# A change to a kernel

A Trainium2 kernel in raw Bass. Each change is traced through the code before it is run; then its result is given, and at the end why.

## The inputs

From the reference program:

~~~python
D_MODEL = 1024
BATCH = 1
SEQ = 512
DEPTH = 1
RET_HEADS = 4
RET_QK_DIM = 128
RET_V_DIM = 256
RET_CHUNK = 128
RET_QK_WIDTH = RET_HEADS * RET_QK_DIM
RET_V_WIDTH = RET_HEADS * RET_V_DIM
ROPE_BASE = 10000.0
SGU_GROUPS = 4
SGU_GROUP_DIM = 256
SGU_CHUNK = 128
SGU_WIDTH = SGU_GROUPS * SGU_GROUP_DIM
IN_WIDTHS = (RET_QK_WIDTH, RET_QK_WIDTH, RET_V_WIDTH, RET_V_WIDTH, SGU_WIDTH, SGU_WIDTH, D_MODEL, D_MODEL)
IN_WIDTH = 7168
IN_SPLITS = (512, 1024, 2048, 3072, 4096, 5120, 6144)
PEER_HEADS = 8
PEER_N_KEYS = 128
PEER_N_EXPERTS = PEER_N_KEYS * PEER_N_KEYS
PEER_KEY_DIM = 256
PEER_HALF = PEER_KEY_DIM // 2
PEER_TOPK = 16
PEER_TOKEN_BLOCK = 128
N_MOD = 6
EPS = 1e-6
_first_inputs = first_inputs
_narrow_inputs = first_inputs
DEPTH_2 = 2
CTX_LEN = 256
GRID_W = 64
BLOCK = 128
WINDOW = 128
NEG_INF = -1e30
H_A = 8
HKV_A = 2
G_A = H_A // HKV_A
HD_A = 64
SCALE_A = HD_A ** -0.5
H_B = 8
Q_LORA = 384
KV_LORA = 256
NOPE_B = 64
ROPE_B = 32
V_B = 64
W_C = 512
def setup_inputs(seed=0):
    out = dict(first_inputs(seed))
    for name, value in second_inputs(seed + 1).items():
        if name != "x":
            out[name + "_2"] = value
    return out
def setup_inputs(seed=0):
    import zlib
    import numpy as np
    out = dict(_drawn_inputs(seed))
    spreads = {}
    factors = {'c_2': 2.751,
     'ctx_2': 42.282,
     'c_ctx_2': 41.87,
     'b_mod_2': 8.0,
     'g_pre_2': 8.0,
     'g_post_2': 8.0,
     'sink_2': 8.0,
     'g_qa_2': 64.0,
     'w_qb_2': 37.139,
     'g_kva_2': 64.0,
     'w_kvb_2': 36.604,
     'conv_w_2': 2.753}
    for name, (base, spread) in spreads.items():
        noise = np.random.default_rng([zlib.crc32(name.encode()), seed]).standard_normal(out[name].shape)
        drawn = base * np.exp(spread * noise) if base else spread * noise
        out[name] = jnp.asarray(drawn.astype(out[name].dtype))
    for name, factor in factors.items():
        out[name] = (out[name] * factor).astype(out[name].dtype)
    return out
~~~

## The kernel

This version passes the check below. Parts that the changes do not touch are left out, as marked.

~~~python
import numpy as np
import concourse.bass as bass
from concourse import mybir
from contextlib import ExitStack
P = 128
D = 1024
T = 512
C = 256
A = T + C
KD = D // P
TX, TA = T // P, A // P
EPS = 1e-6
RET_H, RET_DK, RET_DV = 4, 128, 256
PH, PK, NK = 8, 16, 128
# ... lines 15 to 24 left out
RING = 8
QUAD, QUADS = 32, 4
SPREAD = (1, 2, 3, 0)
SLOTS = 4
# ... lines 29 to 41 left out
ROWS = 4
# ... lines 43 to 56 left out
NC = NC1 + NC2
# ... lines 58 to 80 left out
class Plan:
    def __init__(self):
        self.jobs, self.by_key, self.ranks = [], {}, {"A": 0, "V": 0}
        self.chunks, self.free, self.chunk_at = [], [], {}
        self.splits, self.split_at, self.split_of, self.limit, self.look = [], {}, {}, np.inf, LOOK
        self.summing, self.mods, self.in_bank = {}, [None] * MODS0, {}
    def chunk(self, key, what, split=True):
        n = len(self.chunks)
        self.chunk_at[key] = n
        self.chunks.append(what)
        self.free.append(None)
        if split:
            self.split_at[key] = self.split_of[n] = len(self.splits)
            self.splits.append(n)
    def mod(self, count=1):
        for _ in range(min(count, MODS - len(self.mods))):
            self.mods.append(len(self.chunks))
            self.chunk(("mod", len(self.mods) - 1), ("mod", len(self.mods) - 1), False)
    def job(self, key, owner, frees=(), bank=None):
        j = Job()
        j.key, j.owner, j.fill, j.rank = key, owner, len(self.jobs), self.ranks[owner]
        j.bank = j.fill % RING if bank is None else bank
        j.before = self.in_bank.get(j.bank)
        self.in_bank[j.bank] = j
        j.split = min(len(self.splits) - 1 + self.look, self.limit)
        self.ranks[owner] += 1
        self.jobs.append(j)
        assert key not in self.by_key
        self.by_key[key] = j
        for c in frees:
            self.free[self.chunk_at[c]] = j.fill + 1
    def summed(self, key):
        self.summing[self.chunk_at[key]] = len(self.summing) + 1
# ... lines 114 to 124 left out
def make_plan():
    p = Plan()
    def lin(key, what, owner, n, cols=("x",)):
        for f in range(n):
# ... lines 129 to 144 stand in the diff
    p.limit = -1
    p.job(("norm1",), "A", bank=0)
    p.job(("vectors", 0), "A", bank=1)
    for g, b in zip(SPREAD, (5, 6, 7, 0)):
        p.job(("norm1", "to", g), "V" if g in SPREAD[2:] else "A", bank=b)
    p.job(("folded", 0), "V", bank=3)
# ... lines 151 to 154 left out
    p.chunk(("qk", 0), ("w_in", 0, 0))
    p.chunk(("qk", 1), ("w_in", 0, 1))
    for f in range(10):
        if f < 8:
            if f >= 2:
                p.chunk(("qk", f), ("w_in", 0, f))
                p.mod()
# ... lines 162 to 168 stand in the diff
        if h:
            for e in range(2):
# ... lines 171 to 177 stand in the diff
            p.chunk((name, f), ("w_in", at, f))
            if name == "u" or f >= 6:
                p.mod()
            p.job((name, f, "x"), "A", [(name, f)])
            if name == "g_ret" and f == 1:
                for h in range(RET_H):
# ... lines 184 to 186 left out
    for gate, at, name in (("gate_a", 5120, "ret_out"), ("gate_b", 6144, "sgu_out")):
# ... lines 188 to 229 left out
    for l in range(LAYERS):
# ... lines 231 to 344 left out
        def merge(b):
# ... lines 346 to 350 left out
            for f in range(8):
# ... lines 352 to 355 left out
                for c in xc:
                    last = f % 2 == 1 and c == xc[-1]
# ... lines 358 to 425 left out
class Counts:
    def __init__(self, eng, plan):
        self.eng, self.plan = eng, plan
        self.made, self.taken, self.last = {}, {}, None
# ... lines 430 to 432 left out
    def inc(self, sem):
        self.made[sem.name] = self.made.get(sem.name, 0) + 1
        self.last = sem
        return 1
    def own(self):
        return self.last, self.at(self.last, self.made[self.last.name])
    def next(self, sem, n=1):
        self.taken[sem.name] = self.taken.get(sem.name, 0) + n
        return self.at(sem, self.taken[sem.name])
    def filling(self, filled, key):
        return self.at(filled, self.plan.by_key[key].fill + 1)
    def reading(self, sem, key):
# ... lines 445 to 453 stand in the diff
    f32r = mybir.dt.float32r
    x_dram = nc.dram_tensor("x_kept", [P, KD, A], f32, kind="Internal").ap()
    rows_dram = nc.dram_tensor("rows_kept", [P, TX, D], f32, kind="Internal").ap()
    gates_dram = nc.dram_tensor("gates_by_expert", [NK // KPT, P, NTB, KPT * TB], f32, kind="Internal").ap()
    ge_dram = nc.dram_tensor("gelu_by_expert", [NK, P, TN], f32, kind="Internal").ap()
    xt_dram = nc.dram_tensor("x_between", [P, KD, T], f32, kind="Internal").ap()
    ctx = ExitStack()
    with ctx:
        def sb(name, shape, dt=f32):
            return ctx.enter_context(nc.sbuf_tensor(name, shape, dt))
        vec = sb("vec", [P, NVEC])
        consts = {n: sb(n, [P, w]) for n, w in CONSTS}
        ones = sb("ones", [P, P])
        epsc, epsq = sb("epsc", [P, 1]), sb("epsq", [P, 1])
        epsx = sb("epsx", [P, 1])
        mod = sb("mod", [P, 96, 3])
# ... lines 470 to 479 left out
        inv = sb("inv", [P, TA, 8])
# ... lines 481 to 486 left out
        def place(name, at, *dims, dt=f32):
            assert at + int(np.prod(dims)) <= POOL, name
            return nc.alloc_sbuf_tensor_at(name, [P, *dims], dt, offset=pool0 + 4 * at)
        WR = place("WR", 0, SLOTS, KD, P)
        WH, WL = place("WH", 4096, SLOTS, KD, P, dt=f32r), place("WL", 8192, SLOTS, KD, P, dt=f32r)
        X0 = 12288
        bank = [ctx.enter_context(nc.psum_tensor(f"bank{b}", [P, 512], f32)) for b in range(RING)]
        def sem(name):
            return ctx.enter_context(nc.semaphore(name))
        filled = sem("filled")
        act_read, dve_read = sem("act_read"), sem("dve_read")
        act_step, dve_step = sem("act_step"), sem("dve_step")
        w_loaded = [sem(f"w_loaded{s}") for s in range(SLOTS)]
# ... lines 500 to 503 left out
        ge_loaded = [sem(f"ge_loaded{b}") for b in range(GES)]
        xt_stored, xt_back = sem("xt_stored"), sem("xt_back")
# ... lines 506 to 512 stand in the diff
        cvec_ready, decay_loaded = sem("cvec_ready"), sem("decay_loaded")
        ctx_loaded, rest_loaded = sem("ctx_loaded"), sem("rest_loaded")
        small_loaded, tab_loaded, tab2_loaded = sem("small_loaded"), sem("tab_loaded"), sem("tab2_loaded")
        sgu_loaded, sub_loaded, out_done = sem("sgu_loaded"), sem("sub_loaded"), sem("out_done")
# ... lines 517 to 526 left out
        ysq_ready = sem("ysq_ready")
# ... lines 528 to 544 left out
        cr_ready, ch_high, ch_ready = sem("cr_ready"), sem("ch_high"), sem("ch_ready")
        resc_ready, gated_c, first_back = sem("resc_ready"), sem("gated_c"), sem("first_back")
        sink_in, sink_ready = sem("sink_in"), sem("sink_ready")
# ... lines 548 to 554 stand in the diff
            return t[:, tt * P:(tt + 1) * P]
        XT = place("XT", X0, KD, T)
        Hh, Hl = place("Hh", X0 + 4096, KD, T, dt=f32r), place("Hl", X0 + 8192, KD, T, dt=f32r)
        F0 = X0 + 12288
        qT, kT = place("qT", F0, 4, T), place("kT", F0 + 2048, 4, T)
        Vr, ST = place("Vr", F0 + 4096, TX, D), place("ST", F0 + 8192, 2, TX, T)
        yT1 = place("yT1", F0 + 12288, 8, T)
        R1, G1 = place("R1", F0 + 16384, 3, T), place("G1", F0 + 17920, 2, T)
# ... lines 563 to 568 stand in the diff
        uT = place("uT", F0 + 4096, 8, T)
        M1 = place("M1", F0, 8, T)
        yh, yl = place("yh", F0 + 8192, 8, T, dt=f32r), place("yl", F0 + 12288, 8, T, dt=f32r)
        uh, ul = place("uh", F0 + 8192, 8, T, dt=f32r), place("ul", F0 + 4096, 8, T, dt=f32r)
        Mh, Ml = place("Mh", F0 + 12288, 8, T, dt=f32r), place("Ml", F0, 8, T, dt=f32r)
# ... lines 574 to 596 left out
        rows = place("rows", X0, ROWS, D)
# ... lines 598 to 660 left out
        def _(sp):
            k = Counts(sp, plan)
            def load(n):
# ... lines 664 to 670 left out
                what = plan.chunks[n]
# ... lines 672 to 790 left out
        def _(pe):
# ... lines 792 to 796 left out
            def halves(key):
                n = plan.split_at[key]
                pe.wait_ge(w_split, k.at(w_split, n + 1))
                return WH[:, n % SLOTS, :, :], WL[:, n % SLOTS, :, :]
            def three(a, b):
                return [(a[0], b[0]), (a[1], b[0]), (a[0], b[1])]
            def fill(key, calls):
                before = plan.by_key[key].before
                if before:
                    free = act_read if before.owner == "A" else dve_read
                    pe.wait_ge(free, k.reading(free, before.key))
                b = bank[plan.by_key[key].bank]
                for c in calls(b):
                    last = c
                last.then_inc(filled, 1)
            def product(key, out_cols, pairs, rows=P, tiles=None, per=1):
                def calls(b):
                    for n, (a, r) in enumerate(pairs):
                        if tiles is not None and n % per == 0:
                            pe.wait_ge(tiles, k.next(tiles))
                        yield nc.tensor.matmul(b[0:rows, out_cols], a, r, start=n == 0, stop=n == len(pairs) - 1)
                fill(key, calls)
            def in_halves(key, chunk, src, cols):
                before = plan.by_key[key].before
                free = act_read if before.owner == "A" else dve_read
# ... lines 822 to 824 left out
                for j in range(KD):
                    for n, (a, r) in enumerate(three((wh[:, j, :], wl[:, j, :]), [h[:, j, cols] for h in src])):
                        last = nc.tensor.matmul(b, a, r, start=j == 0 and n == 0, stop=j == KD - 1 and n == 2)
                    if j == KD // 2 - 1:
                        yield j
                last.then_inc(filled, 1)
            def linear(key, chunk, src, cols, rows=P, tiles=None):
                wh, wl = halves(chunk)
                pairs = []
# ... lines 834 to 836 left out
            def by_tile(parts, src):
                banks = []
                for key, chunk, cols in parts:
                    before = plan.by_key[key].before
                    if before:
                        free = act_read if before.owner == "A" else dve_read
                        pe.wait_ge(free, k.reading(free, before.key))
                    banks.append(bank[plan.by_key[key].bank][:, 0:cols.stop - cols.start])
                split = [halves(chunk) for _, chunk, _ in parts]
                for j in range(KD):
                    pe.wait_ge(h_ready, k.next(h_ready))
                    for (key, _, cols), b, (wh, wl) in zip(parts, banks, split):
                        for n, (a, r) in enumerate(three((wh[:, j, :], wl[:, j, :]), [h[:, j, cols] for h in src])):
                            last = nc.tensor.matmul(b, a, r, start=j == 0 and n == 0, stop=j == KD - 1 and n == 2)
                        if j == KD - 1:
                            last.then_inc(filled, 1)
                    yield j
            def two_chunks(parts, src, cols):
                banks = []
                for key, _ in parts:
                    before = plan.by_key[key].before
                    free = act_read if before.owner == "A" else dve_read
                    pe.wait_ge(free, k.reading(free, before.key))
                    banks.append(bank[plan.by_key[key].bank][:, 0:cols.stop - cols.start])
                for tiles in ((0, 1, 2), (3, 4, 5), (6, 7)):
                    for i, (_, chunk) in enumerate(parts):
                        wh, wl = halves(chunk)
                        for j in tiles:
                            if i == 0:
                                pe.wait_ge(t_split, k.next(t_split))
                            for n, (a, r) in enumerate(three((wh[:, j, :], wl[:, j, :]), [h[:, j, cols] for h in src])):
                                last = nc.tensor.matmul(banks[i], a, r, start=j == 0 and n == 0, stop=j == KD - 1 and n == 2)
                        if tiles[-1] == KD - 1:
                            last.then_inc(filled, 1)
            def out_rows(l):
                for pair in range(4):
                    for s in range(2):
                        halves((("wo", l), 2 * pair + s))
                    s0 = plan.split_at[(("wo", l), 2 * pair)] % SLOTS
                    assert s0 % 2 == 0
                    groups = ((0, 1, 2), (3, 4, 5), (6, 7)) if pair == 0 else (range(KD),)
                    for tiles in groups:
                        for t in range(TX):
                            job = plan.by_key[(("wo", l), pair, t)]
                            if tiles[0] == 0:
                                free = act_read if job.before.owner == "A" else dve_read
                                pe.wait_ge(free, k.reading(free, job.before.key))
                            b = bank[job.bank][:, 0:256]
                            for j in tiles:
                                if pair == 0 and t == 0:
                                    pe.wait_ge(t_split, k.next(t_split))
                                for n, (a, r) in enumerate(three([col(h[:, j, :], t) for h in H2["x"]],
                                                                 [w[:, s0:s0 + 2, j, :] for w in (WH, WL)])):
                                    last = nc.tensor.matmul(b, a, r, start=j == 0 and n == 0, stop=j == KD - 1 and n == 2)
                            if tiles[-1] == KD - 1:
                                last.then_inc(filled, 1)
            def together(parts, src):
# ... lines 894 to 912 stand in the diff
                    for j in range(n):
                        if ready is not None:
                            pe.wait_ge(ready, k.next(ready))
                        for g in range(QUADS):
                            yield nc.tensor.matmul(b[QUAD * g:QUAD * (g + 1), 0:q], ones[:, 0:QUAD],
# ... lines 918 to 938 left out
            def folded(j):
                pe.wait_ge(act_read, k.reading(act_read, ("vectors", j)))
# ... lines 941 to 957 left out
            for f in range(2, 10):
                if f < 8:
                    linear(("qk", f), ("qk", f), H1, slice(0, T))
                pe.wait_ge(act_read, k.reading(act_read, ("qk", f - 2)))
                product(("qkp", f - 2), slice(0, T), [(consts["perm128"][:, :], R1[:, (f - 2) % 3, :])])
            token_rows("v")
            def ret_values(h):
                pe.wait_ge(dve_read, k.reading(dve_read, ("s", h, TX - 1)))
                for e in range(2):
                    def calls(b, h=h, e=e):
                        for jt in range(TX):
                            yield nc.tensor.matmul(
# ... lines 970 to 988 stand in the diff
                    for h in range(RET_H):
                        yield nc.tensor.matmul(b[QUAD * h:QUAD * (h + 1), :], ones[:, 0:QUAD], XW[:, 2 * h + e, :],
# ... lines 991 to 1019 left out
            for f in range(17):
# ... lines 1021 to 1035 left out
                if f:
                    pe.wait_ge(act_read, k.reading(act_read, ("pq", f - 1)))
# ... lines 1038 to 1066 left out
            for c in range(NK):
                wh, wl = halves(("V", c))
                pe.wait_ge(t_split, k.next(t_split))
                for dd in V_ORDER:
                    if c == 0:
                        old = sums[dd].before
                        free = act_read if old.owner == "A" else dve_read
                        pe.wait_ge(free, k.reading(free, old.key))
                    pairs = three((wh[:, dd, :], wl[:, dd, :]), (ah[:, c % 4, :], al[:, c % 4, :]))
# ... lines 1076 to 1082 stand in the diff
                    .then_inc(filled, 1)
            def first_sums():
                q = T // QUADS
                both = [plan.by_key[key] for key in (("pre", 0, "x"), ("final",))]
                for job in both:
                    free = act_read if job.before.owner == "A" else dve_read
                    pe.wait_ge(free, k.reading(free, job.before.key))
                bp, bf = (bank[job.bank] for job in both)
                pe.wait_ge(gw_ready, KD)
                for n, j in enumerate(V_ORDER):
                    pe.wait_ge(sq_ready, k.next(sq_ready))
                    on = dict(start=n == 0, stop=n == KD - 1)
                    for g in range(QUADS):
                        last = nc.tensor.matmul(bp[QUAD * g:QUAD * (g + 1), 0:q], gw[:, j, :],
                                                X2W[:, j, g * q:(g + 1) * q], **on)
                    if n == KD - 1:
                        last.then_inc(filled, 1)
                    for g in range(QUADS):
                        last = nc.tensor.matmul(bf[QUAD * g:QUAD * (g + 1), 0:q], ones[:, 0:QUAD],
                                                X2W[:, j, g * q:(g + 1) * q], **on)
                    if n == KD - 1:
                        last.then_inc(filled, 1)
            for l in range(LAYERS):
# ... lines 1106 to 1138 left out
                def queries_a():
                    for i in range(6):
# ... lines 1141 to 1145 left out
                        if i:
                            f = KEY_FIRST[i - 1]
                            pe.wait_ge(act_read, k.reading(act_read, ("qa", l, f, "x")))
# ... lines 1149 to 1197 left out
                            pe.wait_ge(act_read, k.reading(act_read, ("T", "A", l, 2 * j + 1, 1 if len(tiles) > 4 else 0)
                                                           if j else ("vat", l, "c")))
# ... lines 1200 to 1242 left out
                            pe.wait_ge(act_read, k.reading(act_read, ("T", "B", l, 2 * j + 1, 1 if len(tiles) > 4 else 0)))
# ... lines 1244 to 1265 left out
                def merge(b):
# ... lines 1267 to 1270 left out
                    for f in range(8):
# ... lines 1272 to 1278 left out
                        for c in xc:
                            pairs = []
# ... lines 1281 to 1359 left out
        def _(act):
            k = Counts(act, plan)
            dma = act.dma_start
            dma(vec[:, :], d["vec"][:, :]).then_inc(vec_loaded, 16)
            def high(n):
# ... lines 1365 to 1371 stand in the diff
            split = [0]
            def ahead(key):
                while split[0] <= min(plan.by_key[key].split, len(plan.splits) - 1):
                    high(split[0])
                    split[0] += 1
            def through(chunk):
# ... lines 1378 to 1380 left out
            def filled_at(key):
                ahead(key)
                return k.filling(filled, key)
            def dve_at(key):
                ahead(key)
                return k.reading(dve_read, key)
            def out_of(key, dst, src_cols, func=ACT.Copy, rows=P, **kw):
                act.wait_ge(filled, filled_at(key))
                j = plan.by_key[key]
                assert j.owner == "A" and k.made.get(act_read.name, 0) == j.rank, key
                src = src_cols(bank[j.bank]) if callable(src_cols) else bank[j.bank][0:rows, src_cols]
                act.activation(dst, src, func, **kw).then_inc(act_read, k.inc(act_read))
            def square(src, dst, j, w):
                act.activation(dst[:, j, 0:w], src[:, j, 0:w], ACT.Square).then_inc(sq_ready, k.inc(sq_ready))
# ... lines 1395 to 1403 left out
            def shift(x, hi, scale, bias):
                for j in range(KD):
                    act.wait_ge(xr_ready, k.next(xr_ready))
                    act.activation(x[:, j, 0:T], x[:, j, 0:T], ACT.Identity,
                                   scale=scale(j), bias=bias(j)).then_inc(act_step, k.inc(act_step))
                    act.wait_ge(*k.own())
                    act.activation(hi[:, j, :], x[:, j, 0:T], ACT.Copy).then_inc(t_hi, k.inc(t_hi))
            def shift_c(l, j):
                act.wait_ge(cr_ready, k.next(cr_ready))
                act.activation(Hch[:, j, :], work_c(l)[:, j, :], ACT.Identity,
                               bias=mod[:, 48 + 24 * l + j, 2:3]).then_inc(ch_high, k.inc(ch_high))
            def shift_x(l, j):
                act.wait_ge(xr_ready, k.next(xr_ready))
                act.activation(Hxh[:, j, :], X2W[:, j, 0:T], ACT.Identity,
                               bias=mod[:, 48 + 24 * l + j, 1:2]).then_inc(t_hi, k.inc(t_hi))
# ... lines 1419 to 1430 left out
            def vectors(j):
                if j >= 2:
                    act.wait_ge(filled, filled_at(("folded", j - 2)))
                out_of(("vectors", j), mrow[:, j % 2, :], slice(0, 256))
            def shifted(j):
                act.wait_ge(xr_ready, k.next(xr_ready))
                act.activation(Hh[:, j, :], XW[:, j, :], ACT.Identity, bias=mod[:, j, 0:1]).then_inc(t_hi, k.inc(t_hi))
# ... lines 1438 to 1454 left out
            for f in range(10):
                if f < 8:
# ... lines 1457 to 1480 stand in the diff
            for f in range(8):
                if f >= 2:
                    act.wait_ge(g_used, k.next(g_used))
                out_of(("g_ret", f, "x"), G1[:, f % 2, :], slice(0, T), ACT.Silu)
            for f in range(8):
                out_of(("u", f, "x"), uT[:, f, :], slice(0, T), ACT.Gelu)
# ... lines 1487 to 1491 left out
            for f in range(8):
                if f >= 2:
                    act.wait_ge(dve_read, dve_at(("ret_out", f - 2, "x")))
                out_of(("gate_a", f, "x"), G1[:, f % 2, :], slice(0, T), ACT.Sigmoid)
            act.wait_ge(filled, filled_at(("ret_out", 7, "x")))
            for f in range(8):
                high_tile(uh[:, f, :], uT[:, f, :])
            for f in range(10):
                if f < 8:
                    act.wait_ge(dve_read, dve_at((("sgu_out", f - 2) if f >= 2 else ("ret_out", f + 6)) + ("x",)))
# ... lines 1502 to 1509 left out
            for f in range(8):
                act.wait_ge(dve_read, dve_at(("w_out", f, "x")))
                square(XT, XW, f, T)
                if f == 3:
                    act.wait_ge(raw_loaded, 16)
                    act.activation(Cs[:, :, :], Cr[:, :, :], ACT.Square).then_inc(cs_ready, 1)
# ... lines 1516 to 1523 left out
            for f in range(17):
                for g in (0, 1) if f == 0 else (f + 1,) if f < 15 else ():
                    if g >= 2:
                        act.wait_ge(filled, filled_at(("sc", g - 2)))
# ... lines 1528 to 1538 left out
            def store_gelu(b):
                act.wait_ge(act_read, k.reading(act_read, ("U", b)))
# ... lines 1541 to 1548 left out
            def gates_out(tt, q):
# ... lines 1550 to 1553 left out
                    act.wait_ge(g_stored[sl], 16 * (tb // 2))
                out_of(("g", tt, q), Gs[:, sl, :, (n % 4) * 4:(n % 4) * 4 + 4].rearrange("p k t -> p t k"),
                       lambda b: b[:, :].rearrange("p (t n) -> p t n", t=4))
# ... lines 1557 to 1563 stand in the diff
                    store_gelu(b - 1)
                if b >= 2:
                    act.wait_ge(ge_stored[b % 2], 16 * (b // 2))
# ... lines 1567 to 1580 left out
            for c in range(NK):
# ... lines 1582 to 1589 left out
                if c == 24:
                    act.wait_ge(dots_done, 1)
                    act.activation(dots, dots, ACT.Gelu).then_inc(dots_gelu, 1)
# ... lines 1593 to 1603 left out
            for j in V_ORDER:
                act.wait_ge(dve_read, dve_at(("V", j)))
                square(X2, X2W, j, T)
            for l in range(LAYERS):
# ... lines 1608 to 1664 left out
                def softmax_row(kind, us, u):
                    h, qb, lo, hi = us[u]
                    row = Srow[kind][u % 4][:, 0:(hi - lo) * P + C]
                    act.wait_ge(dve_read, dve_at(("S", kind, l, u, 1)))
                    act.activation(row, row, ACT.Exp, scale=-1.0, bias=least[:, qb, h:h + 1],
                                   accum_out=total[:, qb, h:h + 1]).then_inc(p_ready, k.inc(p_ready))
# ... lines 1671 to 1816 left out
                def projected(key, f, c, last):
                    n_ = T if c == "x" else C
                    act.wait_ge(filled, filled_at(key))
                    act.activation(OS[:, f, xcols(c)], bank[plan.by_key[key].bank][:, 0:n_], ACT.Square)\
                        .then_inc(sq_ready if last else os_ready, k.inc(sq_ready if last else os_ready))
# ... lines 1822 to 1830 left out
                for pair in range(4) if not upd else ():
                    for t in range(TX):
                        key = (("wo", l), pair, t)
                        act.wait_ge(filled, filled_at(key))
                        act.activation(squared[:, pair, t, :], bank[plan.by_key[key].bank][:, 0:256], ACT.Square,
                                       accum_out=sumq[:, pair, t:t + 1]).then_inc(part_squared, k.inc(part_squared))
# ... lines 1837 to 1846 left out
                for f in range(8) if upd else ():
# ... lines 1848 to 1854 left out
                    if upd and f == 2:
                        for j in BACK_ORDER:
                            act.wait_ge(resc_ready, k.next(resc_ready))
                            act.activation(X2W[:, j, T:A], X2[:, j, T:A], ACT.Square).then_inc(sq_ready, k.inc(sq_ready))
# ... lines 1859 to 1870 left out
        def _(dve):
            k = Counts(dve, plan)
            v = nc.vector
            v1 = v.scalar_tensor_tensor
# ... lines 1875 to 1881 stand in the diff
                                ALU.subtract).then_inc(w_split, k.inc(w_split))
            def mod_sums(f):
                n = plan.mods[f]
                dve.wait_ge(*k.loaded(w_loaded, n))
                w = WR[:, n % SLOTS, :, :].rearrange("p a b -> p (a b)")
# ... lines 1887 to 1917 left out
            def act_at(key):
                ahead(key)
                return k.reading(act_read, key)
            def bank_of(key):
                ahead(key)
                dve.wait_ge(filled, k.filling(filled, key))
                j = plan.by_key[key]
                assert j.owner == "V" and k.made.get(dve_read.name, 0) == j.rank, key
                return bank[j.bank]
# ... lines 1927 to 1929 left out
            v.memset(ones[:, :], 1.0).then_inc(ones_set, 1)
# ... lines 1931 to 1944 left out
            def inverted(key, r_, w):
                dve.wait_ge(act_read, act_at(key))
# ... lines 1947 to 1950 left out
                    v.tensor_copy(r_[:, g * q:(g + 1) * q], bank_of((*key, "to", g))[:, 0:q])\
# ... lines 1952 to 2015 left out
            for f in range(8):
                dst = qT[:, f, :] if f < 4 else kT[:, f - 4, :]
                dve.wait_ge(act_read, act_at(("qk", f)))
                v.tensor_tensor(dst, R1[:, f % 3, :], cosR, ALU.mult).then_inc(dve_step, k.inc(dve_step))
                b = bank_of(("qkp", f))
                v.tensor_tensor(G1[:, f % 2, :], b[:, :], sinR, ALU.mult).then_inc(dve_read, k.inc(dve_read))
# ... lines 2022 to 2027 stand in the diff
                    if h >= 2:
                        dve.wait_ge(filled, k.filling(filled, ("y", h - 2, 1)))
# ... lines 2030 to 2044 stand in the diff
            for t in range(TX):
                done = ln_row if t == TX - 1 else dve_step
                v.bn_aggr(mv[:, t, :], stats[:, t, :, :].rearrange("p a b -> p (a b)")).then_inc(done, k.inc(done))
# ... lines 2048 to 2055 left out
            dve.wait_ge(act_read, act_at(("var",)))
# ... lines 2057 to 2059 left out
            for t in range(TX):
                v.tensor_tensor(SV[:, t, :], SV[:, t, :], lng[:, :], ALU.mult).then_inc(dve_step, k.inc(dve_step))
            scaled_rows = k.own()
            for h in range(RET_H):
                b = bank_of(("spread", h))
                for e in range(2):
                    f = 2 * h + e
                    done = dve_read if e else dve_step
                    v1(yT1[:, f, :], yT1[:, f, :], V("retg", f), b[:, :], ALU.mult, ALU.mult).then_inc(done, k.inc(done))
            normed_y = k.own()
            dve.wait_ge(*scaled_rows)
            for f in range(8):
                if f < TX:
                    v.tensor_tensor(SV[:, f, :], SV[:, f, :], lnb[:, :], ALU.add).then_inc(vn_ready, k.inc(vn_ready))
                dve.wait_ge(act_read, act_at(("g_ret", f, "x")))
                if f == 0:
                    dve.wait_ge(*normed_y)
                v.tensor_tensor(yT1[:, f, :], yT1[:, f, :], G1[:, f % 2, :], ALU.mult).then_inc(g_used, k.inc(g_used))
# ... lines 2078 to 2080 left out
            for f in range(8):
# ... lines 2082 to 2088 left out
                dve.wait_ge(act_read, k.reading(act_read, ("u", f, "x")))
# ... lines 2090 to 2093 left out
            for f in range(8):
                dve.wait_ge(act_read, act_at(("gate_a", f, "x")))
# ... lines 2096 to 2099 left out
            for f in range(10):
                if f < 8:
                    dve.wait_ge(act_read, act_at(("gate_b", f, "x")))
# ... lines 2103 to 2276 left out
            def weighted(i):
# ... lines 2278 to 2281 left out
                else:
                    dve.wait_ge(row_used, PICKS + i - 1)
                    v1(a, r, dots[:, i:i + 1], a, ALU.mult, ALU.add).then_inc(row_used, k.inc(row_used))
# ... lines 2285 to 2290 left out
            def hots(tt, q):
                n = tt * (P // 4) + q
                if q == 0:
                    dve.wait_ge(dve_read, k.reading(dve_read, ("kt", tt)))
# ... lines 2295 to 2302 left out
            def gated_act(c):
                u = c // KPT
                dve.wait_ge(ge_loaded[c % GES], 16 * (c // GES + 1))
                dve.wait_ge(g_loaded[u % 2], 16 * (2 + GATE_PARTS * (u // 2)))
                inner = geV[:, c % GES, :].rearrange("p (n t) -> p n t", n=NTB)
# ... lines 2308 to 2314 stand in the diff
                for tt in DENSE:
                    if b == GATE_AT[tt] + 2:
# ... lines 2317 to 2344 left out
            summed = 0
# ... lines 2346 to 2426 left out
                            v.tensor_tensor_reduce(Srow["A"][u % 4][:, at:at + n_], b[:, 0:n_], add, -HDA ** -0.5, bound,
                                                   ALU.add, ALU.min,
                                                   least[:, qb, h:h + 1] if part else firsts[:, u % 8:u % 8 + 1])\
# ... lines 2430 to 2684 left out
def tiles_of(w):
    k, n = w.shape
    return w.reshape(k // P, P, n).transpose(1, 0, 2).reshape(P, k // P * n)
def lay_chunk(what, a):
    kind, rest = what[0], what[1:]
    if kind == "mod":
        f = rest[0]
        w = a["w_ada"][0] if f < 48 else a["w_mod_2"][(f - 48) // 24]
        f = f if f < 48 else (f - 48) % 24
        return w[:, f * P:(f + 1) * P].T
# ... lines 2695 to 2700 stand in the diff
    if kind == "qa":
        w, f = a["w_in_2"][rest[0]], rest[1]
        if f == 4:
            return tiles_of(w[:, IN_AT["ka"]:IN_AT["ka"] + P])
        return tiles_of(np.concatenate([w[:, h * HDA:(h + 1) * HDA] for h in (f, f + 4)], axis=1))
    if kind == "za":
# ... lines 2707 to 2739 left out
def swap(n, half, at=0):
# ... lines 2741 to 2746 left out
def shape_constants():
# ... lines 2748 to 2751 left out
    inv = (f(10000.0) ** (-np.arange(64, dtype=f) * f(2.0) / f(128))).astype(f)
# ... lines 2753 to 2758 left out
    def axial(rot):
        row, c = np.repeat(np.arange(T // 64, dtype=f), 64), np.tile(np.arange(64, dtype=f), T // 64)
# ... lines 2761 to 2777 left out
    plan = make_plan()
    weights = np.empty((len(plan.row_of), P, KD * P), np.float32)
    for n, row in plan.row_of.items():
# ... lines 2781 to 2814 left out
~~~

## The check

Each version is built for the chip and then run in the instruction-level simulator with its race detector on. The run must end, and the outputs must be finite and agree with the reference within bounds. A version can fail by a data race, a semaphore race, a deadlock, NaN or inf, wrong values, a read of memory that it has not written, or a refusal by the build. The simulator fills memory that was never written with NaN and refuses most reads of bytes that still belong to an earlier tile.

## Change 1, to the kernel above

~~~diff
--- before.py
+++ after.py
@@ -129,16 +129,15 @@
             p.chunk((key, f), (*what, f))
             for c in cols:
                 p.job((key, f, c), owner, [(key, f)] if c == cols[-1] else [])
-    def rows(key, what, owner, beside, means=False):
-        for pair in range(4):
-            for s in range(2):
-                p.chunk((key, 2 * pair + s), (*what, 2 * pair + s))
-                p.mod(beside[2 * pair + s])
+    def rows(key, at, owner, beside):
+        for half in range(2):
+            for m in range(KD // 2):
+                p.chunk((key, half, m), ("w_rows", at, half, m))
+                p.mod(beside[4 * half + m])
+                if m < KD // 2 - 1:
+                    p.summed((key, half, m))
             for t in range(TX):
-                p.job((key, pair, t), owner, [(key, 2 * pair + s) for s in range(2)] if t == TX - 1 else [])
-            if means and pair == 2:
-                for h in range(RET_H):
-                    p.job(("mean", h), "V")
+                p.job((key, half, t), owner, [(key, half, KD // 2 - 1)] if t == TX - 1 else [])
     def spreads(key):
         for g in SPREAD:
             p.job((*key, "to", g), "V" if g in SPREAD[2:] else "A")
@@ -162,7 +161,7 @@
             p.job(("qk", f), "A", [("qk", f)])
         if f >= 2:
             p.job(("qkp", f - 2), "V")
-    rows("v", ("w_in", 1024), "A", [0, 0, 0, 4, 0, 4, 0, 4])
+    rows("v", 1024, "A", [0, 0, 0, 4, 0, 4, 0, 4])
     for h in range(RET_H):
         for jt in range(TX):
             p.job(("s", h, jt), "V")
@@ -171,7 +170,7 @@
                 p.job(("y", h - 1, e), "A")
     for e in range(2):
         p.job(("y", RET_H - 1, e), "A")
-    rows("sv", ("w_in", 4096), "A", [2] * 6 + [1] * 2, True)
+    rows("sv", 4096, "A", [2] * 6 + [1] * 2)
     p.job(("var",), "A")
     for name, at in (("g_ret", 2048), ("u", 3072)):
         for f in range(8):
@@ -445,9 +444,9 @@
         return self.at(sem, self.plan.by_key[key].rank + 1)
     def loaded(self, w_loaded, n):
         return w_loaded[n % SLOTS], 16 * (n // SLOTS + 1)
-    def emptied(self, filled, v_used, n):
+    def emptied(self, filled, w_summed, n):
         c = self.plan.splits[n - SLOTS]
-        return (v_used, self.plan.summing[c]) if c in self.plan.summing else (filled, self.plan.free[c])
+        return (w_summed, self.plan.summing[c]) if c in self.plan.summing else (filled, self.plan.free[c])
 def build(nc, plan, d, out):
     f32, u32, i32 = mybir.dt.float32, mybir.dt.uint32, mybir.dt.int32
     ALU, ACT, AX = mybir.AluOpType, mybir.ActivationFunctionType, mybir.AxisListType.X
@@ -506,7 +505,7 @@
         row_loaded = [sem(f"row_loaded{r}") for r in range(ROWS)]
         row_used, picked = sem("row_used"), sem("picked")
         dots_done, dots_gelu, sparse_done = sem("dots_done"), sem("dots_gelu"), sem("sparse_done")
-        v_used = sem("v_used")
+        w_summed = sem("w_summed")
         gw_ready = sem("gw_ready")
         x_loaded = [sem(f"x_loaded{b}") for b in range(2)]
         vectors_loaded = [sem(f"vectors_loaded{j}") for j in range(KD)]
@@ -548,7 +547,9 @@
         os_ready, os_summed = sem("os_ready"), sem("os_summed")
         part_squared, mean_ready, root_ready = sem("part_squared"), sem("mean_ready"), sem("root_ready")
         out_ready = sem("out_ready")
+        vc_ready = sem("vc_ready")
         block = ctx.enter_context(nc.Block())
+        v_chunks = plan.summing[plan.chunk_at[("V", 0)]] - 1
         def V(name, k=0, n=1):
             return vec[:, VEC[name] + k:VEC[name] + k + n]
         def col(t, tt):
@@ -563,6 +564,7 @@
         unread, stats = place("unread", F0 + 16384, D), place("stats", F0 + 17408, TX, 2, 6)
         lng, lnb = place("lng", F0 + 18944, D), place("lnb", F0 + 19968, D)
         wvec = [place(f"wvec{j}", F0 + 2048 * s, KD, 256) for j, s in enumerate((0, 1, 4, 5, 6, 7, 8, 9))]
+        vsum = inv[:, 0:2, :].rearrange("p a b -> p (a b)")
         mrow, cvec = place("mrow", F0 + 20480, 2, 256), place("cvec", 11264, KD, QUAD)
         SV = place("SV", F0, TX, D)
         XW = place("XW", F0 + 4096, KD, T)
@@ -894,19 +896,25 @@
                 for _ in by_tile(parts, src):
                     pass
             H1 = (Hh, Hl)
-            def token_rows(key, means=None):
-                for pair in range(4):
-                    if means and pair == 3:
-                        means()
-                    for s in range(2):
-                        halves((key, 2 * pair + s))
-                    s0 = plan.split_at[(key, 2 * pair)] % SLOTS
-                    assert s0 % 2 == 0
-                    for t in range(TX):
-                        pairs = []
-                        for j in range(KD):
-                            pairs += three([col(h[:, j, :], t) for h in H1], [w[:, s0:s0 + 2, j, :] for w in (WH, WL)])
-                        product((key, pair, t), slice(0, 256), pairs)
+            def token_rows(key):
+                for half in range(2):
+                    jobs = [plan.by_key[(key, half, t)] for t in range(TX)]
+                    for job in jobs:
+                        free = act_read if job.before.owner == "A" else dve_read
+                        pe.wait_ge(free, k.reading(free, job.before.key))
+                    for m in range(KD // 2):
+                        wide = [w.rearrange("p a b -> p (a b)").rearrange("p (k n) -> p k n", k=2)
+                                for w in halves((key, half, m))]
+                        for t, job in enumerate(jobs):
+                            for i in range(2):
+                                for n, (a, r) in enumerate(three([col(h[:, 2 * m + i, :], t) for h in H1],
+                                                                 [w[:, i, :] for w in wide])):
+                                    last = nc.tensor.matmul(bank[job.bank][:, :], a, r, start=m == i == n == 0,
+                                                            stop=m == KD // 2 - 1 and i == 1 and n == 2)
+                            if m == KD // 2 - 1:
+                                last.then_inc(filled, 1)
+                        if m < KD // 2 - 1:
+                            last.then_inc(w_summed, 1)
             def sum_squares(key, src, n, w, ready=sq_ready):
                 q = w // QUADS
                 def calls(b):
@@ -970,19 +978,16 @@
                                 b[:, jt * P:T], Vr[:, jt, h * RET_DV + e * P:h * RET_DV + (e + 1) * P],
                                 ST[:, h % 2, jt, jt * P:T], start=jt == 0, stop=jt == TX - 1)
                     fill(("y", h, e), calls)
-            pe.wait_ge(act_read, k.reading(act_read, ("v", 3, TX - 1)))
             pe.wait_ge(keys_ready, k.next(keys_ready))
             for h in range(RET_H):
                 for jt in range(TX):
                     product(("s", h, jt), slice(0, T - jt * P), [(col(kT[:, h, :], jt), qT[:, h, jt * P:T])])
+                if h == 1:
+                    pe.wait_ge(vc_ready, k.next(vc_ready, RET_H * TX))
                 if h:
                     ret_values(h - 1)
             ret_values(RET_H - 1)
-            def means():
-                pe.wait_ge(act_read, k.reading(act_read, ("y", RET_H - 1, 1)))
-                for h in range(RET_H):
-                    product(("mean", h), slice(0, T), [(ones[:, :], yT1[:, 2 * h + e, :]) for e in range(2)])
-            token_rows("sv", means)
+            token_rows("sv")
             pe.wait_ge(ysq_ready, k.next(ysq_ready, 2 * RET_H))
             def variances(b):
                 for e in range(2):
@@ -1076,7 +1081,7 @@
                     for n, (a, r) in enumerate(pairs):
                         mm = nc.tensor.matmul(bank[sums[dd].bank][:, 0:TN], a, r, start=c == 0 and n == 0,
                                               stop=c == NK - 1 and n == 2)
-                mm.then_inc(v_used, 1)
+                mm.then_inc(w_summed, 1)
             pe.wait_ge(sparse_done, 1)
             for dd in V_ORDER:
                 nc.tensor.transpose(bank[sums[dd].bank][:, TN:T], acc[:, 0, dd * P:(dd + 1) * P], consts["ident"][:, :])\
@@ -1365,7 +1370,7 @@
                 c = plan.splits[n]
                 act.wait_ge(*k.loaded(w_loaded, c))
                 if n >= SLOTS:
-                    act.wait_ge(*k.emptied(filled, v_used, n))
+                    act.wait_ge(*k.emptied(filled, w_summed, n))
                 act.activation(WH[:, n % SLOTS, :, :].rearrange("p a b -> p (a b)"),
                                WR[:, c % SLOTS, :, :].rearrange("p a b -> p (a b)"), ACT.Copy)\
                     .then_inc(w_hi, k.inc(w_hi))
@@ -1457,24 +1462,28 @@
                     if f >= 3:
                         act.wait_ge(dve_read, dve_at(("qkp", f - 3)))
                     out_of(("qk", f), R1[:, f % 3, :], slice(0, T), scale=1.0 if f < 4 else RET_DK ** -0.5)
-            for pair in range(4):
+            for half in range(2):
                 for t in range(TX):
-                    out_of(("v", pair, t), Vr[:, t, pair * 256:(pair + 1) * 256], slice(0, 256))
+                    key = ("v", half, t)
+                    act.wait_ge(filled, filled_at(key))
+                    act.activation(Vr[:, t, half * 512:half * 512 + 256], bank[plan.by_key[key].bank][:, 0:256], ACT.Identity,
+                                   accum_out=vsum[:, 8 * half + t:8 * half + t + 1]).then_inc(act_step, k.inc(act_step))
+                    out_of(key, Vr[:, t, half * 512 + 256:half * 512 + 512], slice(256, 512), ACT.Identity,
+                           accum_out=vsum[:, 8 * half + 4 + t:8 * half + 4 + t + 1])
             for h in range(RET_H):
                 for e in range(2):
                     out_of(("y", h, e), yT1[:, 2 * h + e, :], slice(0, T))
             act.wait_ge(dve_read, dve_at(("s", RET_H - 1, TX - 1)))
             dma(tab[:, 0:2 * D], d["conds"][:, :]).then_inc(conds_loaded, 16)
-            for pair in range(4):
-                if pair == 1:
+            act.wait_ge(*k.own())
+            for f in range(2 * RET_H):
+                act.activation(XW[:, f, :], yT1[:, f, :], ACT.Square).then_inc(ysq_ready, k.inc(ysq_ready))
+            for half in range(2):
+                if half == 1:
                     act.wait_ge(conds_loaded, 16)
                     act.activation(tab[:, 0:2 * D], tab[:, 0:2 * D], ACT.Silu).then_inc(cond_ready, k.inc(cond_ready))
                 for t in range(TX):
-                    out_of(("sv", pair, t), SV[:, t, pair * 256:(pair + 1) * 256], slice(0, 256), ACT.Gelu)
-                if pair == 2:
-                    for f in range(2 * RET_H):
-                        act.wait_ge(dve_read, dve_at(("mean", f // 2)))
-                        act.activation(XW[:, f, :], yT1[:, f, :], ACT.Square).then_inc(ysq_ready, k.inc(ysq_ready))
+                    out_of(("sv", half, t), SV[:, t, half * 512:(half + 1) * 512], slice(0, 512), ACT.Gelu)
             act.wait_ge(ln_row, k.next(ln_row))
             act.activation(rs[:, :], mv[:, :, 1], ACT.Sqrt, bias=epsc[:, 0:1]).then_inc(r_done, k.inc(r_done))
             out_of(("var",), ST[:, 0, 0, :], slice(0, T), ACT.Sqrt, scale=QUAD * QUAD / RET_DV, bias=epsq[:, 0:1])
@@ -1557,7 +1566,7 @@
             def high_act(c):
                 act.wait_ge(a_ready, c + 1)
                 if c >= 4:
-                    act.wait_ge(v_used, c - 3)
+                    act.wait_ge(w_summed, v_chunks + c - 3)
                 high_tile(ah[:, c % 4, :], geV[:, c % GES, :])
             for b in range(NK):
                 if b:
@@ -1875,7 +1884,7 @@
             def low(n):
                 dve.wait_ge(w_hi, k.at(w_hi, n + 1))
                 if n >= SLOTS:
-                    dve.wait_ge(*k.emptied(filled, v_used, n))
+                    dve.wait_ge(*k.emptied(filled, w_summed, n))
                 v.tensor_tensor(WL[:, n % SLOTS, :, :].rearrange("p a b -> p (a b)"),
                                 WR[:, plan.splits[n] % SLOTS, :, :].rearrange("p a b -> p (a b)"),
                                 WH[:, n % SLOTS, :, :].rearrange("p a b -> p (a b)").bitcast(f32),
@@ -2022,6 +2031,13 @@
                 dve.wait_ge(*k.own())
                 done = keys_ready if f == 7 else dve_step
                 v.tensor_tensor(dst, dst, G1[:, f % 2, :], ALU.add).then_inc(done, k.inc(done))
+            for half in range(2):
+                for t in range(TX):
+                    dve.wait_ge(act_read, act_at(("v", half, t)))
+                    for h in (2 * half, 2 * half + 1):
+                        row = Vr[:, t, h * RET_DV:(h + 1) * RET_DV]
+                        v1(row, vsum[:, 4 * h + t:4 * h + t + 1].to_broadcast([P, RET_DV]), -1.0 / RET_DV, row,
+                           ALU.mult, ALU.add).then_inc(vc_ready, k.inc(vc_ready))
             dve.wait_ge(decay_loaded, 16)
             for h in range(RET_H):
                 for jt in range(TX):
@@ -2030,15 +2046,9 @@
                     b = bank_of(("s", h, jt))
                     v.tensor_tensor(ST[:, h % 2, jt, jt * P:T], b[:, 0:T - jt * P], decay[:, h, 0:T - jt * P],
                                     ALU.mult).then_inc(dve_read, k.inc(dve_read))
-            for h in range(RET_H):
-                b = bank_of(("mean", h))
-                v1(yT1[:, 2 * h, :], b[:, :], -1.0 / RET_DV, yT1[:, 2 * h, :], ALU.mult, ALU.add)\
-                    .then_inc(dve_step, k.inc(dve_step))
-                v1(yT1[:, 2 * h + 1, :], b[:, :], -1.0 / RET_DV, yT1[:, 2 * h + 1, :], ALU.mult, ALU.add)\
-                    .then_inc(dve_read, k.inc(dve_read))
-            for t in range(TX):
-                dve.wait_ge(act_read, act_at(("sv", 3, t)))
-                for half in range(2):
+            for half in range(2):
+                for t in range(TX):
+                    dve.wait_ge(act_read, act_at(("sv", half, t)))
                     v.bn_stats(stats[:, t, half, :], SV[:, t, half * 512:(half + 1) * 512])\
                         .then_inc(dve_step, k.inc(dve_step))
             dve.wait_ge(*k.own())
@@ -2308,7 +2318,7 @@
                 v.tensor_tensor(inner, inner, Gt[u % 2][:, :, c % KPT, :], ALU.mult).then_inc(a_ready, k.inc(a_ready))
             def low_act(c):
                 if c >= 4:
-                    dve.wait_ge(v_used, c - 3)
+                    dve.wait_ge(w_summed, v_chunks + c - 3)
                 low_tile(al[:, c % 4, :], geV[:, c % GES, :], ah[:, c % 4, :])
             following, steps, dotted = choose(SPARSE), AHEAD, 0
             for b in range(NK):
@@ -2695,6 +2705,9 @@
     if kind in ("w_in", "w_ret_out", "w_sgu_out", "w_out", "peer_w_q"):
         at = rest[0] + rest[1] * P
         return tiles_of(a[kind][0][:, at:at + P])
+    if kind == "w_rows":
+        at, half, m = rest
+        return tiles_of(a["w_in"][0][m * 256:(m + 1) * 256, at + half * 512:at + (half + 1) * 512])
     if kind == "in2":
         at = rest[1] + (rest[2] * P if len(rest) > 2 else 0)
         return tiles_of(a["w_in_2"][rest[0]][:, at:at + P])
~~~

### Trace

1. Diff in order.
   - Plan: `rows` now makes 2 halves of 4 chunks and 8 jobs (was 16), with `p.summed` for m 0..2 of each half; the "mean" jobs go.
   - `emptied`: `v_used` becomes `w_summed`; `vc_ready` and `v_chunks` are new.
   - `vsum` is laid over `inv[:, 0:2, :]`.
   - PE: `token_rows` fills four whole banks per half; the wait on ("v", 3, TX-1) and `means` go; a wait on `vc_ready` comes.
   - ACT: v is evacuated in two activations with sums, sv in one of 512 columns; the squares move ahead of sv.
   - DVE: Vr is centred, the y mean subtraction goes, and the stats loop waits per half.
   - Host: `lay_chunk` gains "w_rows".

2. Weight layout. `tiles_of` on a 256 x 512 block gives, per partition, 2 x 512 floats = 1024, the size of one slot (KD x P). PE views the slot as `"p (k n) -> p k n", k=2`, so `w[:, i, :]` holds contraction rows m*256 + i*128 onward, paired with `h[:, 2 * m + i, :]`. First m=0, i=0 is tile 0; last m=3, i=1 is tile 7. The columns are at + half*512 onward. Values match.

3. PSUM groups. The output `bank[job.bank][:, :]` is 512 fp32 = 2 KiB, one bank. `start=m == i == n == 0` chains to all three zero: one start per bank. Stop falls at m=3, i=1, n=2. Four groups are open together, but in four consecutive ring banks, so no start clears another's bits. The Trainium skill's PSUM page gives the one-bank limit and the zero region, and both are kept.

4. Bank release. The last eight jobs before v are qk5, qkp3, qk6, qkp4, qk7, qkp5, qkp6, qkp7. Half 0 waits on the first four and half 1 on the others, through `job.before`. None waits on a v result. For sv, half 0 follows s(3,0..3) and half 1 follows y(2,*) and y(3,*). `k.reading` uses the rank of the owner, and ranks are recomputed by the plan. The removed mean jobs leave both the plan and DVE, so the `bank_of` rank assertion still counts correctly.

5. Does a slot get reused too early? For m<3, `last.then_inc(w_summed, 1)` comes after all four t have used the chunk. Summing values are 1..3, 4..6, 7..9, 10..12 in plan order, as PE issues them. m=3 uses `filled` of job t=3, the last user. V starts at 13, so `v_chunks` = 12, and `v_chunks + c - 3` at c=4 is 13, the first V chunk. The increments are PE's alone and in order.

6. Could splitting ahead lock up? `filled_at(("v", 0, 0))` first splits to chunk index of (v,0,3) plus LOOK. (v,1,0) needs `w_summed` 1, which needs only (v,0,0) split and the half 0 banks freed. DVE reaches the same `ahead` in `act_at(("v", half, t))` after its qkp work, before waiting for act_read. PE needs neither centring nor ACT output to finish half 0. For sv, half 1 needs act_read of y(3,1), which ACT makes before it reaches sv. LOOK's value and the body of DVE's `ahead` are left out.

7. Does moving cond_ready to the start of half 1 starve a modulation chunk? The counts beside qk, v and sv are 6, 12 and 14, unchanged in total and per chunk index (`beside[4 * half + m]`). Whether a chunk before sv half 1 reads the new conds lies in omitted lines; `lay_chunk` switches matrix at f = 48, and with 16 initial ones the sv chunks would end at 47. MODS0 itself is not printed.

8. Row sums. Columns 8*half + t and 8*half + 4 + t equal 4*h + t for h = 2*half and 2*half + 1; maximum 15, inside 16. DVE reads `vsum[:, 4 * h + t]` and Vr columns h*256 onward, both written by ACT. The first activation raises act_step, only the second act_read. Is the first covered? ScalarE is strict FIFO by the Trainium skill's TensorE page, though that is a statement about its queue and not about completion. The removed DVE mean pair relied on the same shape (dve_step, then dve_read waited on by ACT), which shows the checker accepts the later increment as covering the earlier instruction.

9. Centring: in0 is the [P,1] sum broadcast to 256, times -1/256, plus row, in place and element for element. Operands are SBUF fp32 at partition 0. Since y is linear in v and scores do not depend on the value column, the mean over 256 columns vanishes, up to rounding. It equals the removed subtraction.

10. `vc_ready`: 2*4*2 = 16 increments; PE waits `k.next(vc_ready, RET_H * TX)` = 16 at h == 1, just before `ret_values(0)`, the first read of Vr. That replaces the removed act_read wait as regards Vr. Regarding banks, s(0,*) waits for v half 0 and s(1,*) for v half 1 through `fill`. No cycle: DVE centring waits on ACT's v evacuation, which waits on PE work already ahead of s.

11. Earlier squares: XW is at F0 + 4096, exactly Vr's bytes. Does ACT overwrite Vr under PE? ACT has waited `filled` for y(3,1), the last matmul reading Vr, and that follows vc_ready 16. `act.wait_ge(*k.own())` closes ACT's own read after write on yT1. SV lies over qT and kT; the s matmuls precede y(3,1) on PE too.

12. yT1 is later scaled in place by DVE after `bank_of(("spread", h))`. The printed chain is squares, eight `ysq_ready`, the PE wait for `2 * RET_H`, variances, act_read of ("var",). So DVE's write is behind the squares' reads.

13. Stats: each half row is awaited by its own ("sv", half, t) before `bn_stats` on 512 columns. The last pass is half 1, t=3; then the existing own wait and aggregation.

14. `inv` as a sums buffer: its other uses are not printed; v's sums are written before they are read and finished with by vc_ready. Whether an earlier inv write is unordered cannot be seen.

15. Weighing: the riskiest access is the square into XW over Vr, closed by `out_of(("y", h, e), ...)` waiting on `filled`. The remaining doubt is slot and modulation timing in omitted lines, and other users of `inv`. No printed line shows a fault, so a pass is forecast.

Verdict before the run: it passes the check (chance of passing: 80 in 100).

### Result

The version passed the check. It also gave the right result on a Trainium2 chip.

## Why change 1 passed

A near version failed with a data race:

~~~text
RaceCondition: Single-core race (core 0)
WRITE(vsum_76) without proper synchronization with prior op WRITE(lnb_67) that updates sgu_loaded to 64, but this WRITE only waited on sgu_loaded >= 0. The prior op is SDMA packets on HWDGE queue of Activation (qActDynamicHW) engines 0,1,2,3,4,5,6,7,8,9,10,11,12,13,14,15 (#5 on engine 0).
Prior Instruction I-24118 : ACT DMACopy out=[dt.float32@lnb_67_set:[[1024, 128], [1, 1024]]] in=[dt.float32@in_lnb_set:[[1024, 128], [1, 1024]]] queue=qActDynamicHW mode=Copy oob_is_err=True cce_op=AluOpType.bypass single_packet=False ant_dge_precooked=True  update:S[sgu_loaded]+=16
[cut]
~~~

From that version to this one:

~~~diff
--- before.py
+++ after.py
@@ -565,5 +565,5 @@
         lng, lnb = place("lng", F0 + 18944, D), place("lnb", F0 + 19968, D)
         wvec = [place(f"wvec{j}", F0 + 2048 * s, KD, 256) for j, s in enumerate((0, 1, 4, 5, 6, 7, 8, 9))]
-        vsum = place("vsum", F0 + 20480, 16)
+        vsum = inv[:, 0:2, :].rearrange("p a b -> p (a b)")
         mrow, cvec = place("mrow", F0 + 20480, 2, 256), place("cvec", 11264, KD, QUAD)
         SV = place("SV", F0, TX, D)
~~~

The easiest place to break was where the 16 row sums live. In this version `vsum = inv[:, 0:2, :]` takes 2 x 8 = 16 columns of `inv`, which `sb` allocates as its own tensor, apart from every `place` address.

The near version used `place("vsum", F0 + 20480, 16)`. But `lnb` is placed at `F0 + 19968` with D = 1024 floats, so it covers F0 + 19968 up to F0 + 20992, and the sums fell on its columns 512 to 527. `place` only asserts the pool limit, so nothing refuses the overlap.

The message names that pair: the write of `vsum_76` against the DMA write of `lnb_67`, which raises `sgu_loaded` to 64, while the write waited only on `sgu_loaded >= 0`. The rule is the checker's, as the message applies it here: an engine's write to bytes that an earlier DMA on an HWDGE queue writes needs a wait between them. Making the write of the sums wait for that load would not have saved the values, since `lnb` is still read by `v.tensor_tensor(SV[:, f, :], SV[:, f, :], lnb[:, :], ALU.add)` after the sums are written.

Two other risks are closed by printed waits: PE takes 16 `vc_ready` increments before `ret_values(0)`, and ACT waits `filled` for the last `y` before it squares into `XW` over `Vr`.

The trace in hindsight. The forecast was right. One clause of step 6 is false as written: PE does need ACT output to finish half 0, among it the `WH` halves that `high` writes and the `act_read` of qk5 and qk6, which step 4 lists; what it does not need is ACT's evacuation of v. The step's conclusion is not affected. Steps 8, 10 and 11 closed the main risks: the column map 4h + t, the 16 `vc_ready` increments, and `XW` over `Vr` (both F0 + 4096, 4096 floats).

The place of `vsum` got only step 14, which left it open ("its other uses are not printed") and did not compare it with the crowded `place` pool, where the near version failed. The pass settles that open doubt about `inv` for the simulator, and the correct chip run agrees with it.

Step 7 rested on a guessed 16 for `MODS0`; step 6 on the unprinted `LOOK` and DVE `ahead`. The pass shows that neither caused a failure here.

To carry over. When a change adds a small scratch buffer at a hand-placed address, compare its range with every neighbour's start plus length, and check which of them have a DMA in flight or a later read at that point.
